# A change to a kernel

A Trainium2 kernel in raw Bass. Each change is traced through the code before it is run; then its result is given, and at the end why.

## The inputs

From the reference program:

~~~python
D_MODEL = 1024
BATCH = 1
SEQ = 1024
DEPTH = 2
DEC_BATCH = 8
DEC_SEQ = 8
PAST_LEN = 8192
PAGE_SIZE = 128
N_AB_LAYERS = (DEPTH + 1) // 2
N_CD_LAYERS = DEPTH // 2
D_A = D_MODEL // 2
CONV_A = 3
N_HEADS_B = 8
NOPE_DIM = 64
ROPE_DIM = 32
V_DIM = 64
Q_RANK = 384
KV_RANK = 256
ROPE_THETA = 10000.0
Q_BLOCK = 128
D_C = D_MODEL // 2
CONV_C = 31
D_D = D_MODEL // 2
G_D = 8
CHUNK = 128
D_FF = ((8 * D_MODEL // 3 + 255) // 256) * 256
D_IN_AB = 3 * D_A + Q_RANK + KV_RANK + ROPE_DIM
D_MIX_AB = D_A + N_HEADS_B * V_DIM
D_IN_CD = 2 * D_C + 2 * D_D
D_MIX_CD = D_C + D_D
EPS = 1e-6
NEG_INF = -1e30
SCALE_B = (NOPE_DIM + ROPE_DIM) ** -0.5
kernel_name = 'hybrid_shortconv_mla_conformer_gmlp_step'
~~~

The reference program's inputs, by name, type and shape:

~~~text
x_prompt: float32 [1, 1024, 1024]
x_sample: float32 [8, 8, 1024]
cache_ckv: float32 [1, 640, 128, 256]
cache_kpe: float32 [1, 640, 128, 32]
state_conv_a: float32 [1, 8, 2, 512]
state_conv_c: float32 [1, 8, 30, 512]
page_table: int32 [8, 64]
c_prompt: float32 [1, 1024]
c_sample: float32 [8, 1024]
w_mod: float32 [2, 1024, 6144]
b_mod: float32 [2, 6144]
norm_mix_pre: float32 [2, 1024]
norm_mix_post: float32 [2, 1024]
norm_ffn_pre: float32 [2, 1024]
norm_ffn_post: float32 [2, 1024]
w_in_ab: float32 [1, 1024, 2208]
conv_a_w: float32 [1, 3, 512]
q_norm: float32 [1, 384]
w_q_up: float32 [1, 384, 768]
kv_norm: float32 [1, 256]
w_kv_up: float32 [1, 256, 1024]
w_out_ab: float32 [1, 1024, 1024]
w_in_cd: float32 [1, 1024, 2048]
conv_c_w: float32 [1, 31, 512]
conv_c_b: float32 [1, 512]
ln_c_g: float32 [1, 512]
ln_c_b: float32 [1, 512]
ln_v_g: float32 [1, 512]
ln_v_b: float32 [1, 512]
w_spatial: float32 [1, 8, 128, 128]
b_spatial: float32 [1, 8, 128]
w_out_cd: float32 [1, 1024, 1024]
w_ffn_gate: float32 [2, 1024, 2816]
w_ffn_up: float32 [2, 1024, 2816]
w_ffn_down: float32 [2, 2816, 1024]
~~~

## The kernel

This version passes the check below. Parts that the changes do not touch are left out, as marked.

~~~python
from contextlib import ExitStack
import numpy as np
import concourse.bass as bass
from concourse import mybir
ALU = mybir.AluOpType
ACT = mybir.ActivationFunctionType
AX = mybir.AxisListType
F32 = mybir.dt.float32
F32R = mybir.dt.float32r
I32 = mybir.dt.int32
ds = bass.ds
P = 128
D = 1024
KD = D // P
NPR = 1024
NB, NT = 8, 8
NSA = NB * NT
T = NPR + NSA
Q = T // 4
DA = 512
KA = DA // P
# ... lines 22 to 34 left out
SCALE = float(QH) ** -0.5
NEG = -1e30
G4 = 4
NPAIR = NB // 2
# ... lines 39 to 45 left out
R_QN, R_KVN, R_CA, R_CB, R_LG, R_LB = 64, 67, 69, 81, 85, 89
NPARB = 93
M_SHM, M_SCM, M_GM, M_SHF, M_SCF, M_GF = 0, 8, 16, 24, 32, 40
NM = 48
class Link:
    def __init__(self, eng, sem, base=0):
        self.eng, self.sem, self.base, self.n = eng, sem, base, 0
    def __call__(self, ins):
        self.n += 1
        ins.then_inc(self.sem, 1)
        self.eng.wait_ge(self.sem, self.base + self.n)
# ... lines 57 to 117 left out
def sems(nc, cm, *names):
    made = [nc.alloc_semaphore(f"{n}_{nc.next_id()}") for n in names]
    cm.owned += made
    return made
def tile(nc, cm, name, shape, dt=F32, side="left"):
    return cm.enter_context(nc.sbuf_tensor(f"{name}_{nc.next_id()}", shape, dt, side=side))
def samples(ap):
    return ap[:, NPR:T].rearrange("p (b t) -> p b t", b=NB)
def stage_setup(c):
    nc = c.nc
    with Stage(nc) as cm:
# ... lines 129 to 136 left out
        loaded, ones_set, sig, act_in, turned, copied, page_set, rows_set = sems(
# ... lines 138 to 207 left out
def stage_modulation(c, X):
# ... lines 209 to 213 left out
    with Stage(nc) as cm:
# ... lines 215 to 227 left out
        c_hi, c_lo, hi_done, lo_done, made, copied, folded, taken, scaled, passed, pe_passed = sems(
# ... lines 229 to 305 left out
        def _(dve):
# ... lines 307 to 320 left out
            def bias(i, u):
# ... lines 322 to 339 left out
        ins = pe.matmul(c.ps[32 * q:32 * q + 32, bank, 0:Q], c.ones[:, 0:32], sq[:, q * Q:(q + 1) * Q],
                        start=start, stop=stop, skip_group_check=True)
# ... lines 342 to 344 left out
        ins = pe.matmul(c.ps[:, bank + q, 0:Q], c.first_rows[32 * q:32 * q + 32, :], packed[32 * q:32 * q + 32, :],
                        start=True, stop=True)
    return ins
def stage_norms(c, X, HS, res=None, pre=None, load=None, spill=None, total=None, ahead=None):
    nc = c.nc
    Y = c.Y
    BY_POOL = (0, 2, 4, 6)
    with Stage(nc) as cm:
        sq = [tile(nc, cm, f"squares{u}", [P, T]) for u in range(4)]
        h = [tile(nc, cm, f"h{u}", [P, NPR]) for u in range(3)]
        hs = tile(nc, cm, "h_samples", [P, KD, NSA])
        rs = [tile(nc, cm, f"row_scale{j}", [P, T]) for j in range(2)]
# ... lines 357 to 370 left out
        def added(eng, k):
# ... lines 372 to 396 left out
        def _(act):
            for j, (src, n) in enumerate(phases):
                for k in range(KD if n < KD else 0):
# ... lines 400 to 406 left out
                    act.activation(sq[k % 4][:, :], src(k), ACT.Square, scale=D ** -0.5).then_inc(squared, 1)
# ... lines 408 to 410 left out
                act.activation(quads(rs[j][:, :]), c.ps[:, 4 * j:4 * j + 4, 0:Q], ACT.Copy).then_inc(scale_set, 1)
            if pre:
                mb = NM * pre[0] + pre[2]
                for k in range(KD):
                    act.wait_ge(scaled, k + 1)
                    b = c.mod[:, mb + k, 0:1]
                    if k in BY_POOL:
                        act.activation(h[k % 3][:, :], h[k % 3][:, :], ACT.Identity, bias=b).then_inc(shifted, 1)
                        act.wait_ge(shifted, BY_POOL.index(k) + 1)
                        act.activation(HS[:, 0, k, 0:NPR], h[k % 3][:, :], ACT.Copy).then_inc(hi_done, 1)
                    else:
                        act.activation(HS[:, 0, k, 0:NPR], h[k % 3][:, :], ACT.Identity, bias=b).then_inc(hi_done, 1)
                act.wait_ge(pre_s, 3)
                act.activation(HS[:, 0, :, NPR:T], hs[:, :, :], ACT.Copy).then_inc(hi_done, 1)
        @block.tensor
        def _(pe):
            for j, (src, n) in enumerate(phases):
                for g in range(groups[j]):
                    if n == 2:
                        pe.wait_ge(paired, sum(groups[:j]) + g + 1)
                    elif n == 1:
                        pe.wait_ge(squared, made[j] + g + 1)
# ... lines 433 to 436 left out
        def _(dve):
            def row_scales(j):
                if phases[j][1] == 2:
                    for g in range(groups[j]):
                        a = 2 * g % 4
                        dve.wait_ge(squared, made[j] + 2 * g + 2)
# ... lines 443 to 448 left out
            def of_samples(part, l):
                m = NM * l + part
                return c.mod[:, m:m + KD, 1:9].unsqueeze(3).broadcast_to([P, KD, NB, NT])
            def by_seq(ap):
                return ap.rearrange("p k (b t) -> p k b t", b=NB)
            if res:
                l, part = res
                m0 = NM * l + part
                row_scales(0)
                step = Link(dve, res_s)
                ys = Y[:, :, NPR:T]
                step(dve.tensor_tensor(ys, ys, rs[0][:, NPR:T].unsqueeze(1).broadcast_to([P, KD, NSA]), ALU.mult))
                def add(k):
                    if k not in BY_POOL:
                        if load is not None:
                            dve.wait_ge(x_in if k < KD // 2 else x_in2, 16)
                        dve.wait_ge(gated, k + 1)
                        dve.tensor_tensor(X[:, k, :], X[:, k, :], Y[:, k, :], ALU.add).then_inc(added_dve, 1)
                for k in range(KD):
                    dve.scalar_tensor_tensor(out=Y[:, k, 0:NPR], in0=Y[:, k, 0:NPR], scalar=c.mod[:, m0 + k, 0:1],
                                             in1=rs[0][:, 0:NPR], op0=ALU.mult, op1=ALU.mult).then_inc(gated, 1)
                    if k == 0:
                        step(dve.tensor_tensor(by_seq(ys), by_seq(ys), of_samples(part, l), ALU.mult))
# ... lines 472 to 474 left out
            if pre:
                l, p_scale, p_shift = pre
                ma, mb = NM * l + p_scale, NM * l + p_shift
                j = len(phases) - 1
                row_scales(j)
                r = rs[j]
                step = Link(dve, pre_s)
                def low(k):
                    if k not in BY_POOL:
                        dve.wait_ge(hi_done, k + 1)
                        dve.scalar_tensor_tensor(out=HS[:, 1, k, 0:NPR], in0=h[k % 3][:, :], scalar=c.mod[:, mb + k, 0:1],
                                                 in1=HS[:, 0, k, 0:NPR].bitcast(F32), op0=ALU.add, op1=ALU.subtract
                                                 ).then_inc(lo_dve, 1)
                for k in range(KD):
                    if k >= 3:
                        lo_set(dve, k - 3)
                    dve.scalar_tensor_tensor(out=h[k % 3][:, :], in0=X[:, k, 0:NPR], scalar=c.mod[:, ma + k, 0:1],
                                             in1=r[:, 0:NPR], op0=ALU.mult, op1=ALU.mult).then_inc(scaled, 1)
                    if k >= 1:
                        low(k - 1)
                    if k == 0:
                        step(dve.tensor_tensor(hs[:, :, :], X[:, :, NPR:T],
                                               r[:, NPR:T].unsqueeze(1).broadcast_to([P, KD, NSA]), ALU.mult))
                    elif k == 1:
                        step(dve.tensor_tensor(by_seq(hs[:, :, :]), by_seq(hs[:, :, :]), of_samples(p_scale, l), ALU.mult))
                    elif k == 2:
                        step(dve.tensor_tensor(by_seq(hs[:, :, :]), by_seq(hs[:, :, :]), of_samples(p_shift, l), ALU.add))
                low(KD - 1)
                dve.wait_ge(hi_done, KD + 1)
                dve.tensor_tensor(HS[:, 1, :, NPR:T], hs[:, :, :], HS[:, 0, :, NPR:T].bitcast(F32), ALU.subtract
                                  ).then_inc(lo_dve, 1)
        @block.gpsimd
        def _(pool):
            if res:
                pool.wait_ge(res_s, 2)
                for k in BY_POOL:
                    if load is not None:
                        pool.wait_ge(x_in if k < KD // 2 else x_in2, 16)
                    pool.wait_ge(gated, k + 1)
                    pool.tensor_tensor(X[:, k, :], X[:, k, :], Y[:, k, :], ALU.add).then_inc(added_pool, 1)
            if pre:
                for k in BY_POOL:
                    pool.wait_ge(hi_done, k + 1)
                    pool.tensor_tensor(HS[:, 1, k, 0:NPR], h[k % 3][:, :], HS[:, 0, k, 0:NPR].bitcast(F32),
                                       ALU.subtract).then_inc(lo_pool, 1)
class Stream:
    def __init__(self, c, cm, K, KM=P):
# ... lines 522 to 525 left out
        self.loaded = sems(nc, cm, "w_loaded0", "w_loaded1")
        self.hi_done = sems(nc, cm, "w_hi0", "w_hi1")
        self.lo_done = sems(nc, cm, "w_lo0", "w_lo1")
        self.computed, self.emptied, self.passed = sems(nc, cm, "computed", "emptied", "passed")
# ... lines 530 to 535 left out
    def hi(self, act, u, turn, n, m=P):
        act.wait_ge(self.loaded[u], 16 * turn + 16)
        act.wait_ge(self.computed, n + 1)
        act.activation(self.w[u][:, 0, :, 0:m], self.raw[u][:, :, 0:m], ACT.Copy).then_inc(self.hi_done[u], 1)
    def lo(self, pool, u, turn, m=P):
        pool.wait_ge(self.hi_done[u], turn + 1)
        pool.tensor_tensor(self.w[u][:, 1, :, 0:m], self.raw[u][:, :, 0:m], self.w[u][:, 0, :, 0:m].bitcast(F32),
                           ALU.subtract).then_inc(self.lo_done[u], 1)
# ... lines 544 to 551 left out
    def products(self, pe, u, turn, n, HS, m=P):
# ... lines 553 to 555 left out
def three_pass(pe, ps, bank, w, HS, K, col, m, k0=0, k1=None):
# ... lines 557 to 567 left out
HALF_D = KD // 2
NGRP = NFG
class Units:
# ... lines 571 to 574 left out
    def mix(d, q):
        return 4 * d + q if d < HALF_D else 4 * HALF_D + 4 * q + d - HALF_D
# ... lines 577 to 596 left out
def stage_tail(c, HS, l, w_out, spill, nxt, out):
    nc = c.nc
    Y = c.Y
# ... lines 600 to 602 left out
    QP = NPR - 3 * Q
    with Stage(nc) as cm:
        raw = [tile(nc, cm, f"w_raw{u}", [P, KD * P]) for u in range(NRAW)]
        w = [tile(nc, cm, f"w_split{u}", [P, 2, KD * P], F32R) for u in range(NSLOT)]
        hid = tile(nc, cm, "hid", [P, 2, 2, T], F32R)
        sg = tile(nc, cm, "sg", [P, T])
        xc = tile(nc, cm, "x_part", [P, NXB, Q])
# ... lines 610 to 616 stand in the diff
        (w_hi, w_lo, computed, freed_act, freed_dve, y_squared, y_added, y_summed, y_inv, y_root, scaled, x_added, x_squared,
         x_acc, x_summed, x_inv, x_root, h_made, h_hi, h_lo, s_step, x_stored) = sems(
# ... lines 619 to 629 stand in the diff
            return slice(q * Q, (q + 1) * Q)
        def src(t):
            if t < KD:
# ... lines 633 to 650 left out
        def turn_out(pe, t):
            n = P if t < NPR // P else NSA
            q = min(3, (t * P + n - 1) // Q)
            pe.wait_ge(x_added, 32 + 8 * (q + 1))
            if t < 3:
                pe.wait_ge(freed_dve, U.LAST + 4 * KD - U.P1)
            else:
                pe.wait_ge(o_copied, t - 2)
            for k in range(KD):
                ins = pe.transpose(c.ps[0:n, out_bank(t) + k // 4, (k % 4) * P:(k % 4 + 1) * P],
                                   Y[:, k, t * P:t * P + n], c.ident)
            ins.then_inc(turned, 1)
        def copy_out(eng, t):
            if t < 0:
                return
            n = P if t < NPR // P else NSA
            eng.wait_ge(turned, t + 1)
            if t >= 2:
                eng.wait_ge(o_out[t % 2], 16 * (t // 2))
            eng.wait_ge(o_copied, t)
            dst = raw[t % 2][0:n, :].rearrange("p (a n) -> p a n", a=2)
            s = c.ps[0:n, out_bank(t):out_bank(t) + 2, :]
            if t % 2:
                eng.activation(dst, s, ACT.Copy).then_inc(o_copied, 1)
            else:
                eng.tensor_copy(dst, s).then_inc(o_copied, 1)
        @block.sync
        def _(sp):
# ... lines 679 to 683 left out
            def load_x(p, q, k):
# ... lines 685 to 689 left out
                sp.dma_start(xc[:, n % NXB, :], spill[:, k, qs(q)]).then_inc(x_in[n % NXB], 16)
            def store_x(p, q):
                sp.wait_ge(x_added, 32 * p + 8 * q + 8)
                sp.dma_start(spill[:, :, qs(q)], Y[:, :, qs(q)]).then_inc(x_stored, 16)
# ... lines 694 to 703 left out
                load(T_LAST + f, wd_d[(NGRP - 1) * FG + f * P:(NGRP - 1) * FG + (f + 1) * P, :], 1, f)
            for q in range(4):
                for k in range(KD):
                    load_x(1, q, k)
                if nxt:
                    store_x(1, q)
                for t in ((), (0,), (1, 2), range(3, NPR // P + 1))[q] if out else ():
                    sp.wait_ge(o_copied, t + 1)
                    n = P if t < NPR // P else NSA
                    dst = c.y_prompt[0, t * P:(t + 1) * P, :] if n == P else c.y_sample.rearrange("b t d -> (b t) d")
                    sp.dma_start(dst, raw[t % 2][0:n, :]).then_inc(o_out[t % 2], 16)
            if nxt:
                sp.wait_ge(x_stored, 16 * 8)
# ... lines 717 to 720 left out
        def _(pe):
# ... lines 722 to 730 left out
            def product(n, b, t, slot, q):
# ... lines 732 to 734 left out
                for k in range(KD):
                    for j, (a, e) in enumerate(((0, 0), (0, 1), (1, 0))):
                        ins = pe.matmul(bank(b), wt[:, a, k, :], HS[:, e, k, qs(q)], start=(k == 0 and j == 0),
                                        stop=(k == KD - 1 and j == 2))
                ins.then_inc(computed, 1)
            def down(n, b, slots, d, q):
                free(n)
                for f in range(2):
                    for j, (a, e) in enumerate(((0, 0), (0, 1), (1, 0))):
# ... lines 744 to 780 stand in the diff
            with pe.Fori(1, NGRP) as i:
                for q in range(4):
                    product(U.gate(i, 0, q), U.gate(0, 0, q), group_tile(i, 0), 0, q)
                pe.wait_ge(hid_lo, 8 * i)
# ... lines 785 to 795 left out
            for q in range(4):
                if q == 0:
                    pe.wait_ge(hid_lo, 8 * NGRP - 3)
# ... lines 799 to 818 stand in the diff
        @block.scalar
        def _(act):
            def to_hi(t, slot, u, turn, done):
                if done is not None:
                    act.wait_ge(computed, done)
                act.wait_ge(w_in[u], 16 * turn + 16)
                act.activation(w[slot][:, 0, :], raw[u][:, :], ACT.Copy).then_inc(w_hi, 1)
            def pre_hi(t):
                done = None
                if t >= NSLOT:
                    done = U.mix(t - NSLOT, 3) + 1 if t - NSLOT < HALF_D else U.P1
                to_hi(t, t % NSLOT, t % 2, t // 2, done)
            def empty(d, q):
                n = U.mix(d, q)
                act.wait_ge(computed, n + 1)
                if n >= 6:
                    act.wait_ge(y_added, n - 5)
                act.activation(tot[:, qs(q)] if d == 0 else sqa[n % 2][:, :], bank(n), ACT.Square, scale=D ** -0.5
                               ).then_inc(y_squared, 1)
                g = c.mod[:, gate_of + M_GM + d, 0:1]
                if q < 3:
                    act.activation(Y[:, d, qs(q)], bank(n), ACT.Copy, scale=g).then_inc(freed_act, 1)
                else:
                    act.activation(Y[:, d, 3 * Q:NPR], bank(n)[:, 0:QP], ACT.Copy, scale=g)
                    act.activation(Y[:, d, NPR:T], bank(n)[:, QP:Q], ACT.Copy).then_inc(freed_act, 1)
            def root_y(p, q):
                act.wait_ge(y_inv, 2 * (4 * p + q) + 2)
                act.activation(rs[0][:, :], rs[0][:, :], ACT.Sqrt).then_inc(y_root, 1)
            def square_x(p, q):
# ... lines 848 to 873 stand in the diff
                h = U.hid(i, f, q)
# ... lines 875 to 880 stand in the diff
            def hidden(i, f, q):
                act.wait_ge(gated, U.hid(i, f, q) + 1)
                act.activation(hid[:, 0, f, qs(q)], sg[:, qs(q)], ACT.Copy).then_inc(hid_hi, 1)
            shift1 = NM * l + M_SHF
            for t in range(3):
                pre_hi(t)
            for d in range(HALF_D):
# ... lines 888 to 891 left out
            for q in range(4):
                for d in range(HALF_D, KD):
                    empty(d, q)
                if q == 3:
                    pre_hi(KD + 2)
# ... lines 897 to 903 stand in the diff
                for f in range(2):
                    n = U.first(2 * f, q)
                    sigmoid(0, f, q, n, n)
                    hidden(0, f, q)
            def to_hi_group(i, pos, done):
# ... lines 909 to 915 stand in the diff
                first(q)
            for pos in range(2, 6):
                to_hi_group(1, pos, U.G0)
            def step(i, last=False):
                for q in range(4):
                    sigmoid(i, 0, q, U.gate(i, 0, q), U.gate(0, 0, q))
                to_hi_group(i + 1, 0, U.gate(i, 0, 3) + 1)
                if last:
                    to_hi(None, 1, 1, (T_LAST + 1) // 2, U.up(i, 0, 0))
                else:
                    to_hi_group(i + 1, 1, U.up(i, 0, 0))
                    to_hi_group(i + 1, 2, U.up(i, 0, 0))
                for q in range(4):
                    hidden(i, 0, q)
                if not last:
                    to_hi_group(i + 1, 3, U.up(i, 0, 3) + 1)
                for q in range(4):
                    sigmoid(i, 1, q, U.gate(i, 1, q), U.gate(0, 1, q))
                if not last:
                    to_hi_group(i + 1, 4, U.gate(i, 1, 3) + 1)
                for q in range(4):
                    hidden(i, 1, q)
                if not last:
                    to_hi_group(i + 1, 5, U.up(i, 1, 3) + 1)
            with act.Fori(1, NGRP - 1) as i:
                step(i)
# ... lines 942 to 976 stand in the diff
        def _(pool):
            def to_lo(t, slot, u):
# ... lines 979 to 994 stand in the diff
                    pool.wait_ge(x_in[n % NXB], 16 * (n // NXB) + 16)
                    pool.wait_ge(scaled, n + 1)
                    pool.tensor_tensor(Y[:, k, qs(q)], Y[:, k, qs(q)], xc[:, n % NXB, :], ALU.add).then_inc(x_added, 1)
            for t in range(3):
                to_lo(t, t % NSLOT, t % 2)
            for d in range(HALF_D):
# ... lines 1001 to 1004 left out
            for q in range(4):
                for d in range(HALF_D, KD):
# ... lines 1007 to 1011 left out
            with pool.Fori(1, NGRP) as i:
                for pos in range(6):
                    to_lo(group_tile(i, pos), pos, pos % 2)
# ... lines 1015 to 1024 stand in the diff
                return ap.rearrange("p k (b t) -> p k b t", b=NB)
            def of_samples(layer, part):
                m = NM * layer + part
                return c.mod[:, m:m + KD, 1:9].unsqueeze(3).broadcast_to([P, KD, NB, NT])
            def scale_y(p, q, part):
                j = 4 * p + q
                ys = Y[:, :, NPR:T]
                if q == 3:
                    if p == 0:
                        dve.wait_ge(freed_act, U.P1)
                    else:
# ... lines 1036 to 1042 stand in the diff
                dve.wait_ge(y_root, j + 1)
                if q == 3:
                    dve.wait_ge(s_step, 4 * p + 1)
                for k in range(KD):
                    y = Y[:, k, qs(q)]
                    if p == 0:
                        dve.tensor_tensor(y, y, rs[0][:, :], ALU.mult).then_inc(scaled, 1)
                    else:
                        n = Q if q < 3 else QP
                        g = c.mod[:, NM * l + part + k, 0:1]
                        ins = dve.scalar_tensor_tensor(out=y[:, 0:n], in0=y[:, 0:n], scalar=g, in1=rs[0][:, 0:n],
                                                       op0=ALU.mult, op1=ALU.mult)
# ... lines 1055 to 1103 stand in the diff
            def up(i, f, q, n, b, g):
                dve.wait_ge(computed, n + 1)
                dve.wait_ge(freed_dve, g - (U.P1 - 1))
                dve.tensor_tensor(sg[:, qs(q)], sg[:, qs(q)], bank(b), ALU.mult).then_inc(gated, 1)
                dve.wait_ge(gated, U.hid(i, f, q) + 1)
                dve.sem_inc(freed_dve, 1)
            def lower(i, f, q):
                dve.wait_ge(hid_hi, U.hid(i, f, q) + 1)
                dve.tensor_tensor(hid[:, 1, f, qs(q)], sg[:, qs(q)], hid[:, 0, f, qs(q)].bitcast(F32), ALU.subtract
                                  ).then_inc(hid_lo, 1)
# ... lines 1114 to 1123 left out
            def step(i, fresh):
                for q in range(4):
                    gate(i, 0, q, U.gate(i, 0, q), U.gate(0, 0, q))
                for d in range(KD):
                    for q in range(4):
                        n, b = U.down(i, d, q), U.down(0, d, q)
                        dve.wait_ge(computed, n + 1)
                        if fresh:
                            dve.tensor_copy(Y[:, d, qs(q)], bank(b)).then_inc(freed_dve, 1)
                        else:
                            dve.tensor_tensor(Y[:, d, qs(q)], Y[:, d, qs(q)], bank(b), ALU.add).then_inc(freed_dve, 1)
                pair_up(i, 0)
                for q in range(4):
                    gate(i, 1, q, U.gate(i, 1, q), U.gate(0, 1, q))
# ... lines 1138 to 1149 stand in the diff
            step(1, True)
            with dve.Fori(2, NGRP) as i:
                step(i, False)
            def finish(q):
                for d in range(KD):
                    n = U.last(d, q)
                    dve.wait_ge(computed, n + 1)
                    dve.tensor_tensor(Y[:, d, qs(q)], Y[:, d, qs(q)], bank(n), ALU.add).then_inc(y_set, 1)
                    dve.wait_ge(y_set, 8 * q + d + 1)
                    dve.sem_inc(freed_dve, 1)
            finish(0)
# ... lines 1161 to 1177 stand in the diff
def stage_ab_in(c, HS, ya, cq, ckv, kq):
    nc = c.nc
    w = c.w_in_ab[0]
    with Stage(nc) as cm:
        S = Stream(c, cm, KD)
        tg, tx, to, z, y = [tile(nc, cm, n, [P, T]) for n in ("gate_in", "xa", "gate_out", "z", "conv")]
        zs = tile(nc, cm, "z_hist_s", [P, NB, NT + CONVA - 1])
        last = tile(nc, cm, "z_last", [P, KA, 18])
        last_t = tile(nc, cm, "z_last_t", [18, DA])
        conv_step, got_z, made_ya, last_set, last_turned, last_out, stored = sems(
# ... lines 1188 to 1224 left out
        def _(act):
# ... lines 1226 to 1228 left out
            def empty(n, u, dst, lo=0, hi=P):
                act.wait_ge(S.computed, n + 3)
                act.activation(quads(dst), S.set(u)[lo:hi], ACT.Copy).then_inc(S.emptied, 1)
# ... lines 1232 to 1247 left out
        def _(dve):
# ... lines 1249 to 1251 left out
            def conv(i, e):
                j = 2 * i + e
                step = Link(dve, conv_step, STEPS * j)
# ... lines 1255 to 1280 left out
def stage_ab_norms(c, ya, cq, ckv, kq, cos, sin, ctok):
    nc = c.nc
    with Stage(nc) as cm:
        sq = [tile(nc, cm, f"squares{u}", [P, T]) for u in range(3)]
        rs = [tile(nc, cm, f"row_scale{j}", [P, T]) for j in range(2)]
# ... lines 1286 to 1289 left out
        tables, swapped, rope_step, turned, copied, stored, squared, summed, inverse, rooted, spread, scale_set, normed = sems(
            nc, cm, "tables", "swapped", "rope_step", "turned", "copied", "stored", "squared", "summed", "inverse",
            "rooted", "spread", "scale_set", "normed")
        block = cm.enter_context(nc.Block())
        NTL = NPR // P + 1
# ... lines 1295 to 1307 left out
        def _(act):
            for n, (src, k, width, _r, _j) in enumerate(parts):
                if n >= 3:
                    act.wait_ge(summed, n - 2)
                act.activation(sq[n % 3][:, :], src[:, k, :], ACT.Square, scale=width ** -0.5).then_inc(squared, 1)
            act.wait_ge(inverse, 2)
            act.activation(packed[:, :, :], packed[:, :, :], ACT.Sqrt).then_inc(rooted, 1)
            for j in range(2):
                act.wait_ge(spread, j + 1)
                act.activation(quads(rs[j][:, :]), c.ps[:, 4 - 4 * j:8 - 4 * j, 0:Q], ACT.Copy).then_inc(scale_set, 1)
        @block.tensor
        def _(pe):
# ... lines 1320 to 1322 left out
            for n, (_s, _k, _w, _r, j) in enumerate(parts):
                pe.wait_ge(squared, n + 1)
# ... lines 1325 to 1332 left out
            for t in range(NTL):
# ... lines 1334 to 1339 left out
                pe.transpose(c.ps[0:n, b, 2 * P:2 * P + ROPE], kq[64:96, t * P:t * P + n],
                             c.ident[64:96, 64:96]).then_inc(turned, 1)
        @block.vector
        def _(dve):
# ... lines 1344 to 1353 left out
            def norm(n):
                src, k, _w, row, j = parts[n]
                dve.wait_ge(scale_set, j + 1)
                dve.scalar_tensor_tensor(out=src[:, k, :], in0=src[:, k, :], scalar=c.par[:, 1, row:row + 1],
                                         in1=rs[j][:, :], op0=ALU.mult, op1=ALU.mult).then_inc(normed, 1)
            norm(0)
            norm(1)
            for t in range(NTL):
                n = P if t < NTL - 1 else NSA
                b = 4 + t % 4
                dve.wait_ge(turned, t + 1)
                dst = ct[:, t, :] if t < NTL - 1 else ctok[:, :]
# ... lines 1366 to 1369 left out
def stage_attention(c, cq, ckv, kq, cos, sin, yb, qlat, qpe):
    nc = c.nc
    NQ = NPR // P
    with Stage(nc) as cm:
# ... lines 1374 to 1383 left out
        w_in = sems(nc, cm, "w_in0", "w_in1")
        (k_made, k_copied) = sems(nc, cm, "k_made", "k_copied")
        (head_done, q_made, q_copied, swapped, rope_step, kv_made, kv_copied, lat_made, lat_copied,
         scored, masked, biased, exped, inverted, normed, turned, t_copied, valued, v_copied) = sems(
# ... lines 1388 to 1480 left out
        def _(act):
            def exp(i, e, b):
# ... lines 1483 to 1487 left out
                act.activation(pr[b % 2][:, 0:n], sc[b % 2][:, 0:n], ACT.Exp, bias=st[b % 2][:, 1:2],
                               scale=SCALE, accum_out=st[b % 2][:, 2:3]).then_inc(exped, 1)
# ... lines 1490 to 1564 left out
def stage_paged(c, ckv, kq, ctok, qlat, qpe, yb):
# ... lines 1566 to 1571 left out
    with Stage(nc) as cm:
# ... lines 1573 to 1603 left out
        own = c.ps[:, 5, 0:NPAIR * NSA]
# ... lines 1605 to 1726 left out
        def _(act):
# ... lines 1728 to 1751 left out
            for i in range(NPAIR):
                act.activation(own_p[:, i, :], own[:, i * NSA:(i + 1) * NSA], ACT.Exp, bias=own_b[:, i:i + 1],
                               scale=SCALE, accum_out=ls[:, i:i + 1]).then_inc(own_exped, 1)
# ... lines 1755 to 1847 left out
def stage_cd_in(c, HS, yc, U, V):
    nc = c.nc
    w = c.w_in_cd[0]
    with Stage(nc) as cm:
        S = Stream(c, cm, KD)
        sg, ta = [[tile(nc, cm, f"{n}{e}", [P, T]) for e in range(2)] for n in ("sig_g", "a")]
# ... lines 1854 to 1858 left out
        conv_step, got_z, turned, copied, stored = sems(nc, cm, "conv_step", "got_z", "turned", "copied", "stored")
# ... lines 1860 to 1959 left out
def stage_cd_norms(c, yc, U, V, HS):
    nc = c.nc
    NTL = NPR // P + 1
    rows = [P] * (NTL - 1) + [NSA]
    with ExitStack() as sc:
# ... lines 1965 to 1967 left out
        with Stage(nc) as cm:
# ... lines 1969 to 1975 left out
            rs = tile(nc, cm, "row_scale", [P, T])
# ... lines 1977 to 2026 left out
            def _(act):
# ... lines 2028 to 2042 left out
                for t, n in enumerate(rows):
                    act.activation(vn[0:n, t, :], vn[0:n, t, :], ACT.Identity, bias=nmr[0:n, t:t + 1],
                                   scale=rstd[0:n, t:t + 1]).then_inc(v_normed, 1)
                for k in range(KA):
# ... lines 2047 to 2049 left out
                    act.activation(sq[k % 2][:, :], yc[:, k, :], ACT.Sigmoid,
                                   bias=c.par[:, 1, R_LB + k:R_LB + k + 1]).then_inc(sig_done, 1)
# ... lines 2052 to 2103 left out
        with Stage(nc) as cm:
            bias = tile(nc, cm, "b_sp", [P, KA, P])
            b_in, made, biased, gated, y_hi, y_lo, u_hi, u_lo = sems(
# ... lines 2107 to 2170 left out
        c.ps = cm.enter_context(nc.psum_tensor("ps", [P, 8, 512], F32))
        c.cst = tile(nc, cm, "cst", [P, NC])
        c.ones = tile(nc, cm, "ones", [P, P])
        c.par = tile(nc, cm, "par", [P, 3, P])
        c.mod = tile(nc, cm, "mod", [P, 2 * NM, 9])
# ... lines 2176 to 2180 left out
        c.Y = tile(nc, cm, "Y", [P, KD, T])
# ... lines 2182 to 2193 left out
        HS = tile(nc, first, "HS_in", [P, 2, KD, T], F32R, side="right")
        stage_norms(c, c.Y, HS, pre=(0, M_SCM, M_SHM), spill=spill)
# ... lines 2196 to 2213 left out
            HS = tile(nc, cm, "HS", [P, 2, KD, T], F32R, side="right")
# ... lines 2215 to 2223 left out
def shape_constants():
# ... lines 2225 to 2231 left out
    for b in range(NB):
        own = (j[None, :] // NT == b) & (j[None, :] % NT <= t[:, None])
# ... lines 2234 to 2268 left out
~~~

## The check

Each version is built for the chip and then run in the instruction-level simulator with its race detector on. The run must end, and the outputs must be finite and agree with the reference within bounds. A version can fail by a data race, a semaphore race, a deadlock, NaN or inf, wrong values, a read of memory that it has not written, or a refusal by the build. The simulator fills memory that was never written with NaN and refuses most reads of bytes that still belong to an earlier tile. The race detector takes semaphore waits and drains, with what follows from them, as order. Queue order serves between TensorE's matmuls and transposes, except in the row-tile case below; on another engine it does not order a compute instruction's write after an earlier compute instruction's read, whatever the distance. It also counts as data races, when nothing orders them, two engines on one PSUM bank and 32-partition quadrant, reads included; two matmuls from different row tiles of one tiling mode into one bank and quadrant; and two Pool instructions in which different Q7 cores both read or both write the same 16 partitions, the cores being counted from each operand's start partition. A wait on an engine's compute instruction covers its earlier compute instructions. Most reads of SBUF or PSUM bytes last written under another tensor's name are refused, padding included.

## Change 1, to the kernel above

~~~diff
--- before.py
+++ after.py
@@ -610,7 +610,7 @@
         tot = tile(nc, cm, "y_squares", [P, T])
         rs = [tile(nc, cm, f"row_scale{j}", [P, Q]) for j in range(2)]
         sqa = [tile(nc, cm, f"square{u}", [P, Q]) for u in range(2)]
-        tmp = [tile(nc, cm, f"h{u}", [P, Q]) for u in range(2)]
+        sqx = [tile(nc, cm, f"x_square{u}", [P, Q]) for u in range(2)]
         hs = xc[:, :, :].rearrange("p a q -> p (a q)")[:, 0:KD * NSA].rearrange("p (k n) -> p k n", k=KD)
         w_in = sems(nc, cm, *[f"w_in{u}" for u in range(NRAW)])
         x_in = sems(nc, cm, *[f"x_in{u}" for u in range(NXB)])
@@ -619,11 +619,13 @@
             nc, cm, "w_hi", "w_lo", "computed", "freed_act", "freed_dve", "y_squared", "y_added", "y_summed", "y_inv",
             "y_root", "scaled", "x_added", "x_squared", "x_acc", "x_summed", "x_inv", "x_root", "h_made", "h_hi", "h_lo",
             "s_step", "x_stored")
-        sig_done, gated, hid_hi, hid_lo, y_set, f_squared, f_added, turned, o_copied = sems(
-            nc, cm, "sig_done", "gated", "hid_hi", "hid_lo", "y_set", "f_squared", "f_added", "turned", "o_copied")
+        sig_done, gated, hid_hi, hid_lo, y_set, f_squared, f_taken, x_taken, turned, o_copied = sems(
+            nc, cm, "sig_done", "gated", "hid_hi", "hid_lo", "y_set", "f_squared", "f_taken", "x_taken", "turned", "o_copied")
         o_out = sems(nc, cm, "o_out0", "o_out1")
         sp_passed, act_passed, pe_passed = sems(nc, cm, "sp_passed", "act_passed", "pe_passed")
         block = cm.enter_context(nc.Block())
+        h_first = [sg[:, (2 + u) * Q:(3 + u) * Q] for u in range(2)]
+        h_next = [tot[:, u * Q:(u + 1) * Q] for u in range(4)]
         def bank(n):
             return c.ps[:, n % NB6, 0:Q]
         def qs(q):
@@ -744,37 +746,45 @@
                         ins = pe.matmul(bank(b), w[slots[f]][:, a, d * P:(d + 1) * P], hid[:, e, f, qs(q)],
                                         start=(f == 0 and j == 0), stop=(f == 1 and j == 2))
                 ins.then_inc(computed, 1)
-            def sum_y(p, q):
-                if p == 0:
-                    pe.wait_ge(y_added, 12 + 4 * q + 4)
-                else:
-                    pe.wait_ge(f_added, 7 * q + 7)
-                if 4 * p + q >= 1:
-                    pe.wait_ge(y_inv, 2 * (4 * p + q) - 1)
+            def sum_y(q):
+                pe.wait_ge(y_added, 12 + 4 * q + 4)
+                if q >= 1:
+                    pe.wait_ge(y_inv, 2 * q - 1)
                 pe.matmul(c.ps[:, 6, 0:Q], c.ones[:, :], tot[:, qs(q)], start=True, stop=True).then_inc(y_summed, 1)
-            def sum_x(p, q):
-                pe.wait_ge(x_acc, 7 * (4 * p + q) + 7)
-                if 4 * p + q >= 1:
-                    pe.wait_ge(x_inv, 2 * (4 * p + q) - 1)
+            def sum_x(q):
+                pe.wait_ge(x_acc, 7 * q + 7)
+                if q >= 1:
+                    pe.wait_ge(x_inv, 2 * q - 1)
                 pe.matmul(c.ps[:, 7, 0:Q], c.ones[:, :], tot[:, qs(q)], start=True, stop=True).then_inc(x_summed, 1)
-            def sums_before(p, u, later):
+            def add_f(q, d):
+                pe.wait_ge(f_squared, 8 * q + d + 1)
+                if d == 0:
+                    pe.wait_ge(y_inv, 2 * (4 + q) - 1)
+                ins = pe.matmul(c.ps[:, 6, 0:Q], c.ones[:, :], sqa[d % 2][:, :], start=(d == 0), stop=(d == KD - 1))
+                ins.then_inc(f_taken, 1)
+            def add_xs(q, k):
+                pe.wait_ge(x_squared, 32 + 8 * q + k + 1)
+                if k == 0:
+                    pe.wait_ge(x_inv, 2 * (4 + q) - 1)
+                ins = pe.matmul(c.ps[:, 7, 0:Q], c.ones[:, :], sqx[k % 2][:, :], start=(k == 0), stop=(k == KD - 1))
+                ins.then_inc(x_taken, 1)
+            def sums_before(u, later):
                 q = (u - later) // 4
                 if (u - later) % 4 == 0:
                     if 0 <= q < 4:
-                        sum_y(p, q)
-                q = (u - later) // 4 - 1
-                if (u - later) % 4 == 0 and 0 <= q < 4:
-                    sum_x(p, q)
+                        sum_y(q)
+                    if 1 <= q < 5:
+                        sum_x(q - 1)
             for d in range(HALF_D):
                 for q in range(4):
                     product(U.mix(d, q), U.mix(d, q), d, d % NSLOT, q)
             for q in range(4):
                 for d in range(HALF_D, KD):
-                    sums_before(0, 4 * q + d - HALF_D, 6)
+                    sums_before(4 * q + d - HALF_D, 6)
                     product(U.mix(d, q), U.mix(d, q), d, d % NSLOT, q)
             for q in range(4):
                 for t in range(4):
-                    sums_before(0, 16 + 4 * q + t, 6)
+                    sums_before(16 + 4 * q + t, 6)
                     if t == 0:
                         pe.wait_ge(h_lo, 8 * (q + 1) + (1 if q == 3 else 0))
                     product(U.first(t, q), U.first(t, q), KD + t, (KD + t) % NSLOT, q)
@@ -799,20 +809,23 @@
                 pe.wait_ge(hid_lo, 8 * NGRP - 3 + q)
                 for d in range(KD):
                     down(U.last(d, q), U.last(d, q), (0, 1), d, q)
-                if q == 1:
-                    sum_y(1, 0)
-                if q == 2 and nxt:
-                    sum_x(1, 0)
-            for q in range(4):
-                if q >= 1:
-                    sum_y(1, q)
+                    if q >= 1:
+                        add_f(q - 1, d)
                 if nxt and q >= 2:
-                    sum_x(1, q - 1)
+                    for k in range(KD):
+                        add_xs(q - 2, k)
+                if out and q >= 2:
+                    for t in range(2 * q - 4, 2 * q - 2):
+                        turn_out(pe, t)
+            for d in range(KD):
+                add_f(3, d)
+            for q in range(2, 4):
+                if nxt:
+                    for k in range(KD):
+                        add_xs(q, k)
                 if out:
                     for t in range(2 * q, 2 * q + 2):
                         turn_out(pe, t)
-            if nxt:
-                sum_x(1, 3)
             if out:
                 turn_out(pe, NPR // P)
         gate_of = NM * l
@@ -848,26 +861,41 @@
                 for k in range(KD):
                     n = 32 * p + 8 * q + k
                     act.wait_ge(x_added, n + 1)
-                    if k == 0:
+                    if p == 1:
+                        dst = sqx[k % 2][:, :]
+                        if n >= 34:
+                            act.wait_ge(x_taken, n - 33)
+                    elif k == 0:
                         dst = tot[:, qs(q)]
                     else:
-                        dst = tmp[k % 2][:, :]
+                        dst = sqx[k % 2][:, :]
                         if k >= 3:
-                            act.wait_ge(x_acc, 7 * (4 * p + q) + k - 2)
-                        elif 4 * p + q >= 1:
-                            act.wait_ge(h_lo, 8 * (4 * p + q) + (1 if p else 0))
+                            act.wait_ge(x_acc, 7 * q + k - 2)
+                        elif q >= 1:
+                            act.wait_ge(x_acc, 7 * q)
                     act.activation(dst, Y[:, k, qs(q)], ACT.Square, scale=D ** -0.5).then_inc(x_squared, 1)
             def root_x(p, q):
                 act.wait_ge(x_inv, 2 * (4 * p + q) + 2)
                 act.activation(rs[1][:, :], rs[1][:, :], ACT.Sqrt).then_inc(x_root, 1)
-            def high(p, q, shift):
+            def high(q, shift):
                 n = Q if q < 3 else QP
                 for k in range(KD):
-                    act.wait_ge(h_made, 8 * (4 * p + q) + k + 1)
-                    act.activation(HS[:, 0, k, q * Q:q * Q + n], tmp[k % 2][:, 0:n], ACT.Identity,
+                    act.wait_ge(h_made, 8 * q + k + 1)
+                    act.activation(HS[:, 0, k, q * Q:q * Q + n], h_first[k % 2][:, 0:n], ACT.Identity,
                                    bias=c.mod[:, shift + k, 0:1]).then_inc(h_hi, 1)
                 if q == 3:
-                    act.wait_ge(s_step, 4 * p + 4)
+                    act.wait_ge(s_step, 4)
+                    act.activation(HS[:, 0, :, NPR:T], hs, ACT.Copy).then_inc(h_hi, 1)
+            def scaled_high(q, layer, part, shift):
+                n = Q if q < 3 else QP
+                m = NM * layer
+                for k in range(KD):
+                    act.wait_ge(h_made, 32 + 8 * q + k + 1)
+                    t, bias, scale = h_next[k % 4][:, 0:n], c.mod[:, m + shift + k, 0:1], c.mod[:, m + part + k, 0:1]
+                    act.activation(HS[:, 0, k, q * Q:q * Q + n], t, ACT.Identity, bias=bias, scale=scale)
+                    act.activation(t, t, ACT.Identity, bias=bias, scale=scale).then_inc(h_hi, 1)
+                if q == 3:
+                    act.wait_ge(s_step, 8)
                     act.activation(HS[:, 0, :, NPR:T], hs, ACT.Copy).then_inc(h_hi, 1)
             def sigmoid(i, f, q, n, b):
                 act.wait_ge(computed, n + 1)
@@ -875,6 +903,8 @@
                 if isinstance(i, int) and i == 0:
                     if f == 1:
                         act.wait_ge(hid_lo, h)
+                    elif q >= 2:
+                        act.wait_ge(h_lo, 33)
                 else:
                     act.wait_ge(hid_lo, h - 3)
                 act.activation(sg[:, qs(q)], bank(b), ACT.Sigmoid).then_inc(sig_done, 1)
@@ -897,7 +927,7 @@
                     pre_hi(KD + 3)
                 if q >= 1:
                     root_x(0, q - 1)
-                    high(0, q - 1, shift1)
+                    high(q - 1, shift1)
                 root_y(0, q)
                 square_x(0, q)
             def first(q):
@@ -909,7 +939,7 @@
                 to_hi(None, pos, pos % 2, i * 3 + (3 + pos // 2), done)
             first(0)
             root_x(0, 3)
-            high(0, 3, shift1)
+            high(3, shift1)
             to_hi_group(1, 0, U.P1)
             to_hi_group(1, 1, U.P1)
             for q in range(1, 4):
@@ -942,35 +972,22 @@
             step(NGRP - 1, True)
             def square_f(q):
                 for d in range(KD):
-                    act.wait_ge(y_set, 8 * q + d + 1)
-                    if d == 0:
-                        dst = tot[:, qs(q)]
-                    else:
-                        dst = sqa[d % 2][:, :]
-                        if d >= 3:
-                            act.wait_ge(f_added, 7 * q + d - 2)
-                        elif q >= 1:
-                            act.wait_ge(f_added, 7 * q)
-                    act.activation(dst, Y[:, d, qs(q)], ACT.Square, scale=D ** -0.5).then_inc(f_squared, 1)
+                    n = 8 * q + d
+                    act.wait_ge(y_set, n + 1)
+                    if n >= 2:
+                        act.wait_ge(f_taken, n - 1)
+                    act.activation(sqa[d % 2][:, :], Y[:, d, qs(q)], ACT.Square, scale=D ** -0.5).then_inc(f_squared, 1)
             square_f(0)
-            square_f(1)
             for q in range(4):
-                if q == 1:
-                    square_f(2)
-                if nxt and q >= 1:
-                    root_x(1, q - 1)
-                    high(1, q - 1, NM * nxt[0] + nxt[2])
-                if q == 1:
-                    square_f(3)
+                if q < 3:
+                    square_f(q + 1)
                 root_y(1, q)
                 if nxt:
                     square_x(1, q)
+                    root_x(1, q)
+                    scaled_high(q, *nxt)
                 if out:
-                    for t in range(2 * q - 1, 2 * q):
-                        copy_out(act, t)
-            if nxt:
-                root_x(1, 3)
-                high(1, 3, NM * nxt[0] + nxt[2])
+                    copy_out(act, 2 * q - 1)
             if out:
                 copy_out(act, 7)
         @block.gpsimd
@@ -979,16 +996,16 @@
                 pool.wait_ge(w_hi, t + 1)
                 pool.tensor_tensor(w[slot][:, 1, :], raw[u][:, :], w[slot][:, 0, :].bitcast(F32), ALU.subtract
                                    ).then_inc(w_lo, 1)
-            def add_square(n, q, buf, squared, added, idx, own):
-                pool.wait_ge(squared, n + 1)
+            def add_square(n, q, own):
+                pool.wait_ge(y_squared, n + 1)
                 if own > 0:
-                    pool.wait_ge(added, own)
-                pool.tensor_tensor(tot[:, qs(q)], tot[:, qs(q)], sqa[buf][:, :], ALU.add).then_inc(added, 1)
+                    pool.wait_ge(y_added, own)
+                pool.tensor_tensor(tot[:, qs(q)], tot[:, qs(q)], sqa[n % 2][:, :], ALU.add).then_inc(y_added, 1)
             def add_mix(d, q):
                 if d > 0:
                     n = U.mix(d, q)
                     own = U.mix(d - 1, q) - 3
-                    add_square(n, q, n % 2, y_squared, y_added, n - 4, own)
+                    add_square(n, q, own)
             def add_x(p, q):
                 for k in range(KD):
                     n = 32 * p + 8 * q + k
@@ -1015,10 +1032,13 @@
             for f in range(2):
                 to_lo(T_LAST + f, f, f)
             for q in range(4):
-                for s in ((0, 1), (2, 3), (), ())[q]:
-                    for d in range(1, KD):
-                        add_square(8 * s + d, s, d % 2, f_squared, f_added, 7 * s + d - 1, 7 * s + d - 1)
                 add_x(1, q)
+                if nxt:
+                    n = Q if q < 3 else QP
+                    for k in range(KD):
+                        pool.wait_ge(h_hi, 34 + 8 * q + k)
+                        pool.tensor_tensor(HS[:, 1, k, q * Q:q * Q + n], h_next[k % 4][:, 0:n],
+                                           HS[:, 0, k, q * Q:q * Q + n].bitcast(F32), ALU.subtract).then_inc(h_lo, 1)
         @block.vector
         def _(dve):
             def by_seq(ap):
@@ -1036,7 +1056,10 @@
                         dve.wait_ge(y_set, 32)
                         dve.wait_ge(f_squared, 32)
                     dve.tensor_tensor(by_seq(ys), by_seq(ys), of_samples(l, part), ALU.mult).then_inc(s_step, 1)
-                dve.wait_ge(y_summed, j + 1)
+                if p == 0:
+                    dve.wait_ge(y_summed, q + 1)
+                else:
+                    dve.wait_ge(f_taken, 8 * q + 8)
                 dve.tensor_scalar(rs[0][:, :], c.ps[:, 6, 0:Q], EPS, None, ALU.add).then_inc(y_inv, 1)
                 dve.wait_ge(y_inv, 2 * j + 1)
                 dve.reciprocal(rs[0][:, :], rs[0][:, :]).then_inc(y_inv, 1)
@@ -1055,49 +1078,64 @@
                         if q == 3:
                             ins = dve.tensor_tensor(y[:, n:Q], y[:, n:Q], rs[0][:, n:Q], ALU.mult)
                         ins.then_inc(scaled, 1)
-            def sum_squares(p, q):
-                j = 4 * p + q
+            def sum_squares(q):
                 for k in range(1, KD):
-                    n = 32 * p + 8 * q + k
+                    n = 8 * q + k
                     dve.wait_ge(x_squared, n + 1)
                     if k > 1:
-                        dve.wait_ge(x_acc, 7 * j + k - 1)
-                    dve.tensor_tensor(tot[:, qs(q)], tot[:, qs(q)], tmp[k % 2][:, :], ALU.add).then_inc(x_acc, 1)
-            def make_h(p, q, layer, part, shift):
-                j = 4 * p + q
-                dve.wait_ge(x_summed, j + 1)
+                        dve.wait_ge(x_acc, 7 * q + k - 1)
+                    dve.tensor_tensor(tot[:, qs(q)], tot[:, qs(q)], sqx[k % 2][:, :], ALU.add).then_inc(x_acc, 1)
+            def invert_x(j, need):
+                dve.wait_ge(x_summed if j < 4 else x_taken, need)
                 dve.tensor_scalar(rs[1][:, :], c.ps[:, 7, 0:Q], EPS, None, ALU.add).then_inc(x_inv, 1)
                 dve.wait_ge(x_inv, 2 * j + 1)
                 dve.reciprocal(rs[1][:, :], rs[1][:, :]).then_inc(x_inv, 1)
                 dve.wait_ge(x_root, j + 1)
+            def samples_h(p, layer, part, shift):
+                step = Link(dve, s_step, 4 * p + 1)
+                step(dve.tensor_tensor(hs, Y[:, :, NPR:T], rs[1][:, QP:Q].unsqueeze(1).broadcast_to([P, KD, NSA]),
+                                       ALU.mult))
+                step(dve.tensor_tensor(by_seq(hs), by_seq(hs), of_samples(layer, part), ALU.mult))
+                step(dve.tensor_tensor(by_seq(hs), by_seq(hs), of_samples(layer, shift), ALU.add))
+            def samples_low(p):
+                dve.wait_ge(h_hi, 33 * p + 33)
+                if p:
+                    dve.wait_ge(h_lo, 33 + 32)
+                dve.tensor_tensor(HS[:, 1, :, NPR:T], hs, HS[:, 0, :, NPR:T].bitcast(F32), ALU.subtract
+                                  ).then_inc(h_lo, 1)
+            def make_h(q):
+                invert_x(q, q + 1)
                 n = Q if q < 3 else QP
                 def low(k):
-                    dve.wait_ge(h_hi, 8 * j + p + k + 1)
-                    dve.scalar_tensor_tensor(out=HS[:, 1, k, q * Q:q * Q + n], in0=tmp[k % 2][:, 0:n],
-                                             scalar=c.mod[:, NM * layer + shift + k, 0:1],
+                    dve.wait_ge(h_hi, 8 * q + k + 1)
+                    dve.scalar_tensor_tensor(out=HS[:, 1, k, q * Q:q * Q + n], in0=h_first[k % 2][:, 0:n],
+                                             scalar=c.mod[:, NM * l + M_SHF + k, 0:1],
                                              in1=HS[:, 0, k, q * Q:q * Q + n].bitcast(F32),
                                              op0=ALU.add, op1=ALU.subtract).then_inc(h_lo, 1)
                 if q == 3:
-                    step = Link(dve, s_step, 4 * p + 1)
-                    step(dve.tensor_tensor(hs, Y[:, :, NPR:T], rs[1][:, QP:Q].unsqueeze(1).broadcast_to([P, KD, NSA]),
-                                           ALU.mult))
-                    step(dve.tensor_tensor(by_seq(hs), by_seq(hs), of_samples(layer, part), ALU.mult))
-                    step(dve.tensor_tensor(by_seq(hs), by_seq(hs), of_samples(layer, shift), ALU.add))
+                    samples_h(0, l, M_SCF, M_SHF)
                 for k in range(KD):
-                    if k >= 2:
-                        dve.wait_ge(h_lo, 8 * j + p + k - 1)
-                    elif j >= 1 or k >= 0:
-                        dve.wait_ge(x_acc, 7 * j + 7)
-                    dve.scalar_tensor_tensor(out=tmp[k % 2][:, 0:n], in0=Y[:, k, q * Q:q * Q + n],
-                                             scalar=c.mod[:, NM * layer + part + k, 0:1], in1=rs[1][:, 0:n],
+                    if 8 * q + k >= 2:
+                        dve.wait_ge(h_lo, 8 * q + k - 1)
+                    dve.scalar_tensor_tensor(out=h_first[k % 2][:, 0:n], in0=Y[:, k, q * Q:q * Q + n],
+                                             scalar=c.mod[:, NM * l + M_SCF + k, 0:1], in1=rs[1][:, 0:n],
                                              op0=ALU.mult, op1=ALU.mult).then_inc(h_made, 1)
                     if k >= 1:
                         low(k - 1)
                 low(KD - 1)
                 if q == 3:
-                    dve.wait_ge(h_hi, 32 * (p + 1) + p + 1)
-                    dve.tensor_tensor(HS[:, 1, :, NPR:T], hs, HS[:, 0, :, NPR:T].bitcast(F32), ALU.subtract
-                                      ).then_inc(h_lo, 1)
+                    samples_low(0)
+            def scale_x(q, layer, part, shift):
+                invert_x(4 + q, 8 * q + 8)
+                n = Q if q < 3 else QP
+                if q == 3:
+                    samples_h(1, layer, part, shift)
+                for k in range(KD):
+                    dve.wait_ge(h_lo, 33 + 8 * q + k - 3)
+                    dve.tensor_tensor(h_next[k % 4][:, 0:n], Y[:, k, q * Q:q * Q + n], rs[1][:, 0:n], ALU.mult
+                                      ).then_inc(h_made, 1)
+                if q == 3:
+                    samples_low(1)
             def gate(i, f, q, n, b):
                 dve.wait_ge(sig_done, U.hid(i, f, q) + 1)
                 dve.tensor_tensor(sg[:, qs(q)], sg[:, qs(q)], bank(b), ALU.mult).then_inc(freed_dve, 1)
@@ -1138,12 +1176,12 @@
                 pair_up(i, 1)
             for q in range(3):
                 scale_y(0, q, M_GM)
-                sum_squares(0, q)
-                make_h(0, q, l, M_SCF, M_SHF)
+                sum_squares(q)
+                make_h(q)
             scale_y(0, 3, M_GM)
-            sum_squares(0, 3)
+            sum_squares(3)
             first(0)
-            make_h(0, 3, l, M_SCF, M_SHF)
+            make_h(3)
             for q in range(1, 4):
                 first(q)
             dve.wait_ge(x_stored, 64)
@@ -1161,17 +1199,12 @@
             finish(1)
             for q in range(4):
                 scale_y(1, q, M_GF)
+                if q < 2:
+                    finish(q + 2)
                 if nxt:
-                    sum_squares(1, q)
-                if q == 0:
-                    finish(2)
-                if nxt:
-                    make_h(1, q, *nxt)
-                if q == 0:
-                    finish(3)
+                    scale_x(q, *nxt)
                 if out:
-                    for t in range(2 * q - 2, 2 * q - 1):
-                        copy_out(dve, t)
+                    copy_out(dve, 2 * q - 2)
             if out:
                 copy_out(dve, 6)
                 copy_out(dve, 8)
~~~

### Trace

1. Hunks in order.
   - Tiles: `tmp` becomes `sqx`. `h_first` views `sg` quarters 2 and 3; `h_next` views the four `tot` quarters. `f_added` becomes `f_taken` and `x_taken`.
   - PE sums: phase 1 sums accumulate in bank 6 (`add_f`) and bank 7 (`add_xs`) from `sqa`/`sqx`. `sum_y`, `sum_x` keep phase 0 only.
   - PE tail: `add_f` sits among the last `down`s; `add_xs` and `turn_out` move partly into that loop.
   - Scalar: `square_x`, `high`, new `scaled_high`, a `h_lo` wait in `sigmoid`, simpler `square_f`, a new final order.
   - Pool: phase 1 square adds go; a low-part subtraction on `h_next` is added.
   - Vector: `scale_y` waits `f_taken`; `make_h` is split into `invert_x`, `samples_h`, `samples_low`, `scale_x`; the final order changes.

2. `h_first` in `sg`. Could a sigmoid overwrite it early? `first(0)` uses quarter 0 only, and quarter 1 does not overlap. For q of 2 and 3, f=0, `act.wait_ge(h_lo, 33)` needs all 32 lows plus `samples_low(0)`. The Vector engine issues `make_h(3)` before `first(1)`, so that wait can be met. On reuse, at q=0 k=2 the wait is h_lo >= 1, i.e. low(0) done, which itself waited for the `high` read; at q=3 k=7 it is 30, i.e. index 29. Closed by `dve.wait_ge(h_lo, 8 * q + k - 1)`.

3. Bank 7, phase 1. `add_xs(0,0)` waits x_inv 7, which is the `tensor_scalar` read for j=3 (increment 2*3+1). `add_xs(3,0)` waits 13, the read for j=6. The reader waits x_taken 8q+8, so no half-made group is read. `sqx` reuse: n=34 waits x_taken 1, when the matmul has read the buffer of n=32; n=63 waits 30, the matmul for n=61. The first phase 1 writes, n=32 and 33, follow `x_acc` readers that `make_h(3)` passed through `x_summed`. Bank 6 has the same form: y_inv 2*(4+q)-1 and `f_taken` n-1. Closed.

4. `rs[1]`, phase 1. `scale_x` has no low of its own, so does `invert_x` for q+1 overwrite `rs[1]` under the reads for q? Its x_taken needs Scalar squares for q+1, issued after `scaled_high(q)` waited h_made 32+8q+8. The reads are complete by then. Closed.

5. `h_next`, between engines. The Vector write at q=0 k=4 waits h_lo 34, the first Pool low on that quarter. At q=3 k=7 it waits 61, index 27, the previous user of quarter 3. Pool waits h_hi 34+8q+k, i.e. that k's in-place result after 33 earlier increments. `samples_low(1)` waits h_hi 66 and h_lo 65. These counts agree.

6. `h_next`, inside `scaled_high`. The two added lines are
   `act.activation(HS[:, 0, k, q * Q:q * Q + n], t, ACT.Identity, bias=bias, scale=scale)`
   `act.activation(t, t, ACT.Identity, bias=bias, scale=scale).then_inc(h_hi, 1)`
   The first reads t and carries no increment; the second writes the same t. At q=0, k=0, t is `tot[:, 0:Q]`: the first reads columns 0..271, the second writes columns 0..271. Is there a wait between them? None: the only wait in the body is `h_made`, before both. The Scalar queue is FIFO, but the check takes waits and drains as order and does not let queue order on this engine place a write after an earlier read. The next `h_made` wait comes after both and cannot order the pair. So this is an unordered read and write of one SBUF range, repeated for all 32 (q, k) pairs. `stage_norms` differs: there the in-place shift comes first, then `act.wait_ge(shifted, ...)`, then the copy. This suspicion does not close. It occurs wherever `nxt` is set.

7. Operands of that pair are legal: `bias` and `scale` are [P,1] pointer operands, which the Trainium skill's ScalarE page allows for ACTIVATE. The Pool subtraction touches SBUF only. Nothing new is refused there, and space does not grow.

8. `turn_out` inside the last-down loop. At q=2 the tensor queue meets `turn_out(pe, 0)`, which for t<3 does `pe.wait_ge(freed_dve, U.LAST + 4 * KD - U.P1)`. Each product from U.P1 on gives one `freed_dve` increment (`gate`, `up`, `down`, `finish`), and `up` waits `g - (U.P1 - 1)`, which fits that count. The target thus includes all 4*8 = 32 last downs. The definitions of `U.LAST` and `U.last` are left out, but the 4 * KD term and the 32 increments of `finish` fit. The eight downs of q=3 are behind `turn_out(0)` on the same queue, and `finish(3)` waits `computed` for them. The tensor queue waits on the Vector engine, which waits on downs not yet issued. With `out` set, this is a cycle.

9. `rs[0]` without `nxt`. Is the `tensor_scalar` of `scale_y(1,q+1)` after the reads of `scale_y(1,q)`? For q of 0 and 1, `finish(q+2)` waits `y_set` from later Vector instructions, which covers earlier ones. From q=2 to q=3 only `copy_out(dve, 2)` lies between; it needs `turn_out(2)`, whose x_added is 48, the q=1 part. `add_f(3)` now precedes `turn_out(4)`. That ordering looks lost too, but it lies past the cycle of step 8.

10. Which comes first? The calls of `stage_tail` are in left-out lines. With two layers, `nxt` names the following layer (`nxt[0]` is a layer index), while `out` writes `c.y_prompt` and `c.y_sample`, the final outputs. The layer with `nxt` must run before the one with `out`.

11. Forecast: the `scaled_high` pair is unordered on every schedule and is reached in the first layer's tail. The tensor/Vector cycle is equally certain but belongs to the last layer's tail, and the `rs[0]` loss is behind it. The expected first failure is a data race on the `tot` quarter between the two Scalar activations; a hang is the second choice.

Verdict before the run: it fails with a data race (chance of passing: 2 in 100).

### Result

The version deadlocked.

~~~text
DeadlockException: Deadlock detected!
simulate(): machine quiescent with 32 timeline(s) still parked — deadlock:
  core 0 I-17324: parked on SemWait { wait: SyncWait { sync_type: semaphore, id: 116, ant_name: Some("x_added_17094"), wait_mode: sem_ge_imm, wait_value: Some(41), wait_reg: None }, receive_overhead_ns: 0 }
  core 0 I-19625: parked on SemWait { wait: SyncWait { sync_type: semaphore, id: 109, ant_name: Some("freed_dve_17087"), wait_mode: sem_ge_imm, wait_value: Some(528), wait_reg: None }, receive_overhead_ns: 29 }
  core 0 I-20431: parked on SemWait { wait: SyncWait { sync_type: semaphore, id: 133, ant_name: Some("f_taken_17111"), wait_mode: sem_ge_imm, wait_value: Some(17), wait_reg: None }, receive_overhead_ns: 8 }
[cut]
~~~

## Trying a fix

Step 8 found it: `freed_dve` 528 is `turn_out(0)` ahead of the q=3 downs, and `f_taken` 17 is `square_f(2)` at d=2. Its transposes must follow those downs. Steps 6 and 9 name two unordered reuses, of `h_next` and `rs[0]`, which get waits too.

~~~diff
--- before.py
+++ after.py
@@ -620,6 +620,7 @@
             "y_root", "scaled", "x_added", "x_squared", "x_acc", "x_summed", "x_inv", "x_root", "h_made", "h_hi", "h_lo",
             "s_step", "x_stored")
-        sig_done, gated, hid_hi, hid_lo, y_set, f_squared, f_taken, x_taken, turned, o_copied = sems(
-            nc, cm, "sig_done", "gated", "hid_hi", "hid_lo", "y_set", "f_squared", "f_taken", "x_taken", "turned", "o_copied")
+        sig_done, gated, hid_hi, hid_lo, y_set, f_squared, f_taken, x_taken, turned, o_copied, t_read = sems(
+            nc, cm, "sig_done", "gated", "hid_hi", "hid_lo", "y_set", "f_squared", "f_taken", "x_taken", "turned", "o_copied",
+            "t_read")
         o_out = sems(nc, cm, "o_out0", "o_out1")
         sp_passed, act_passed, pe_passed = sems(nc, cm, "sp_passed", "act_passed", "pe_passed")
@@ -815,6 +816,6 @@
                     for k in range(KD):
                         add_xs(q - 2, k)
-                if out and q >= 2:
-                    for t in range(2 * q - 4, 2 * q - 2):
+                if out and q == 3:
+                    for t in range(4):
                         turn_out(pe, t)
             for d in range(KD):
@@ -893,5 +894,6 @@
                     act.wait_ge(h_made, 32 + 8 * q + k + 1)
                     t, bias, scale = h_next[k % 4][:, 0:n], c.mod[:, m + shift + k, 0:1], c.mod[:, m + part + k, 0:1]
-                    act.activation(HS[:, 0, k, q * Q:q * Q + n], t, ACT.Identity, bias=bias, scale=scale)
+                    act.activation(HS[:, 0, k, q * Q:q * Q + n], t, ACT.Identity, bias=bias, scale=scale).then_inc(t_read, 1)
+                    act.wait_ge(t_read, 8 * q + k + 1)
                     act.activation(t, t, ACT.Identity, bias=bias, scale=scale).then_inc(h_hi, 1)
                 if q == 3:
@@ -1061,4 +1063,5 @@
                 else:
                     dve.wait_ge(f_taken, 8 * q + 8)
+                    dve.wait_ge(scaled, 8 * j)
                 dve.tensor_scalar(rs[0][:, :], c.ps[:, 6, 0:Q], EPS, None, ALU.add).then_inc(y_inv, 1)
                 dve.wait_ge(y_inv, 2 * j + 1)
~~~

After the q=3 downs, `finish(3)` can supply 528, and `turn_out(3)` needs only `copy_out(0)`, which precedes `scale_y(1, 2)`. `add_f(2, 5)` precedes the down that first needs a bank from `finish(3)`, so `square_f(2)` can end. `scaled` reaches 8j from earlier Vector work, and `t_read` counts each Scalar read. One more semaphore is used. The remaining risk is a hidden race in the tail or a left-out wait in `free` or `load_x`. Chance of passing: 82 in 100.

The patched version passed the check.

The run confirms that the deadlock is cured, though not on a chip. Given up is transposing tiles 0 and 1 before the q=3 downs; tiles 0 to 3 still precede `add_f(3, d)`. "Needs only `copy_out(0)`" is false: `turn_out(3)` also waits `x_added` for 48. The bank claim rests on the left-out `free`. The failing run met the `scaled_high` pairs of the earlier layer's tail without `t_read` and named no race, and no run left out only the `scaled` wait, so the need of either wait is unproven.

## Why change 1 failed

The rule is in the code: an increment that depends on an instruction queued behind the wait it must satisfy never comes. Before the change every `turn_out` followed the whole loop of last downs. `rs[0]` also had its order: `sum_y(1, 3)` stood behind `turn_out(pe, 4)`, whose `x_added` wait implies the `scaled` increments of q=2. Queue order alone does not put a Vector write after an earlier read. A chip obeying the same semaphores would hang too (not run).

The trace in hindsight. Step 8 found the exact fault; steps 10 and 11 ranked it second. By the stated rule, step 6's suspicion of `scaled_high` holds, since queue order does not place the in-place write after the read. Step 11 went further and made a reported race the expected first failure, with a hang as the second choice; that ranking was false. The run named a deadlock and no race.

Step 10 then used layer order to put that pair first, although the `stage_tail` calls are left out. A traced cycle, in which the missing increments need downs queued behind the wait itself, needs no reading of the detector and should have weighed more.

Step 9's suspicion about `rs[0]` was sound as code reading; the patched version supplies the order through `scaled`. Whether its absence would have been reported was not run.

To carry over. When work is moved earlier on one engine's queue, compute the count each of its waits demands and check that none of those increments depends on instructions now queued behind it, here eight of the 32 last downs.
